# A change to a kernel

A Trainium2 kernel in Tile for eight cores. Each change is traced through the code before it is run; then its result is given, and at the end why.

## The inputs

From the reference program:

~~~python
D_MODEL = 1024
BATCH = 1
SEQ = 2048
DEPTH = 1
DEC_BATCH = 1
DEC_SEQ = 1024
PAST_LEN = 128
MIX_WIDTH = D_MODEL
FOURIER_WIDTH = MIX_WIDTH // 2
FOURIER_GROUP_DIM = 128
FOURIER_GROUPS = FOURIER_WIDTH // FOURIER_GROUP_DIM
SGU_WIDTH = MIX_WIDTH - FOURIER_WIDTH
SGU_HEAD_DIM = 128
SGU_HEADS = SGU_WIDTH // SGU_HEAD_DIM
CHUNK = 128
IN_COLS = FOURIER_WIDTH + 2 * SGU_WIDTH
D_FF = 2816
CONV_WIDTH = 3
EPS = 1e-6
kernel_name = "fnet_gmlp_hybrid_encoder"
_drawn_inputs = setup_float32
def setup_float32(seed: int = 0) -> dict:
    key = jax.random.key(0)
    ks = jax.random.split(key, 16)
    f32 = jnp.float32
    nrm = lambda k, shp, sc: jax.random.normal(k, shp, f32) * sc
    gain = lambda k, shp: 1.0 + 0.05 * jax.random.normal(k, shp, f32)
    return {
        "x_prompt": jax.random.normal(ks[0], (BATCH, SEQ, D_MODEL), f32),
        "x_sample": jax.random.normal(ks[1], (DEC_BATCH, DEC_SEQ, D_MODEL), f32),
        "pre_mix_norm": gain(ks[2], (DEPTH, D_MODEL)),
        "w_in": nrm(ks[3], (DEPTH, D_MODEL, IN_COLS), D_MODEL ** -0.5),
        "sgu_norm": gain(ks[4], (DEPTH, SGU_HEADS, SGU_HEAD_DIM)),
        "w_spatial": nrm(ks[5], (DEPTH, SGU_HEADS, CHUNK, CHUNK), CHUNK ** -0.5),
        "b_spatial": nrm(ks[6], (DEPTH, SGU_HEADS, CHUNK), 0.02),
        "w_out": nrm(ks[7], (DEPTH, MIX_WIDTH, D_MODEL), MIX_WIDTH ** -0.5),
        "post_mix_norm": gain(ks[8], (DEPTH, D_MODEL)),
        "pre_ffn_norm": gain(ks[9], (DEPTH, D_MODEL)),
        "w_up": nrm(ks[10], (DEPTH, D_MODEL, 2 * D_FF), D_MODEL ** -0.5),
        "conv_w": nrm(ks[11], (DEPTH, CONV_WIDTH, 2 * D_FF), CONV_WIDTH ** -0.5),
        "conv_b": nrm(ks[12], (DEPTH, 2 * D_FF), 0.02),
        "w_down": nrm(ks[13], (DEPTH, D_FF, D_MODEL), D_FF ** -0.5),
        "post_ffn_norm": gain(ks[14], (DEPTH, D_MODEL)),
    }
def setup_float32(seed=0):
    import zlib
    import numpy as np
    out = dict(_drawn_inputs(seed))
    spreads = {}
    factors = {'b_spatial': 4.877, 'conv_b': 3.523}
    for name, (base, spread) in spreads.items():
        noise = np.random.default_rng([zlib.crc32(name.encode()), seed]).standard_normal(out[name].shape)
        drawn = base * np.exp(spread * noise) if base else spread * noise
        out[name] = __import__('jax').numpy.asarray(drawn.astype(out[name].dtype))
    for name, factor in factors.items():
        out[name] = (out[name] * factor).astype(out[name].dtype)
    return out
def setup_inputs():
    return {k: jnp.asarray(v).astype(jnp.bfloat16) for k, v in setup_float32(0).items()}
~~~

## The kernel

This version passes the check below.

~~~python
import ml_dtypes
import numpy as np
import concourse.bass as bass
import concourse.tile as tile
from concourse import mybir
from concourse.libnrt import (
    TRN2_NUM_CORES_PER_NODE,
    PhysicalAddress,
    get_dma_mask_from_physical,
    logical_to_physical_core_id,
)
BF = mybir.dt.bfloat16
F32 = mybir.dt.float32
ALU = mybir.AluOpType
ACTF = mybir.ActivationFunctionType
AX = mybir.AxisListType
GROUPS = [list(range(8))]
D = 1024
FF = 2816
NT = FF // 128
EPS = 1e-6
def _route_to_first(arm):
    lg = arm.logical % TRN2_NUM_CORES_PER_NODE
    rank = lg % 8
    dst = logical_to_physical_core_id(lg - rank, arm.node_id_4 & 1, trn_type="TRN2")
    return rank, PhysicalAddress.from_phys(dst), get_dma_mask_from_physical(arm.pa.phys, dst)
def input_shard_spec():
    return {"x_sample": (None, ("core_a", "core_b", "hbm"), None)}
def _tables():
    c = np.arange(128)
    ev = ((c % 2) == 0) / np.sqrt(128)
    od = ((c % 2) == 1) / np.sqrt(128)
    d = np.arange(1, 64)
    ta = np.cos(2 * np.pi * np.outer(c, d) / 128) / np.sqrt(128)
    tb = np.sin(2 * np.pi * np.outer(c, d) / 128) / np.sqrt(128)
    evs = np.concatenate([ev[:, None], ta], axis=1)
    half = np.concatenate([od[:, None], np.zeros((128, 63))], axis=1)
    tch = np.concatenate([evs, od[:, None], tb, evs, evs, half, half], axis=1)
    out = np.zeros((8, 128, 2, 1544), np.float64)
    p = np.arange(128)
    for i in range(8):
        kp = 128 * i + np.arange(129)
        ks = 128 * i + np.concatenate([np.arange(0, 128, 2), np.arange(1, 128, 2)])
        for r in range(8):
            tp = 128 * r + 1 + p
            ang = 2 * np.pi * ((tp[:, None] * kp[None, :]) % 2048) / 2048
            w = np.where(tp == 1024, 0.5, 1.0)[:, None] / np.sqrt(2048)
            cols = slice(129 * r, 129 * r + 129)
            out[i, :, 0, cols] = np.cos(ang) * w
            out[i, :, 1, cols] = -np.sin(ang) * w
        for r in range(4):
            ts = 128 * r + p
            ang = 2 * np.pi * ((ts[:, None] * ks[None, :]) % 1024) / 1024
            cols = slice(1032 + 128 * r, 1160 + 128 * r)
            out[i, :, 0, cols] = np.cos(ang) / np.sqrt(1024)
            out[i, :, 1, cols] = -np.sin(ang) / np.sqrt(1024)
    bf = ml_dtypes.bfloat16
    pr = np.zeros((128, 2), np.uint32)
    for ct in range(2):
        g, s = 2 * ct + p // 64, p % 64
        pr[:, ct] = 128 * g + np.where(s == 0, 64, 128 - s)
    sgn = np.where(p % 64 == 0, 1.0, -1.0).astype(np.float32)[:, None]
    sel = np.zeros((128, 2, 128))
    for g in range(4):
        sel[g, g // 2, 64 * (g % 2)] = 1
    return tch.astype(bf), out.reshape(8, 128, 2 * 1544).astype(bf), pr, sgn, sel.astype(bf)
CS, CB, CA = 0, 1, 2
ORDER = (CA, CB, CS)
COL = {CS: 0, CB: 128, CA: 256}
def kernel(tc, ins, outs):
    with tc.manual_schedule():
        _kernel(tc, ins, outs)
def _kernel(tc, ins, outs):
    nc = tc.nc
    xp, xs = ins["x_prompt"], ins["x_sample"]
    tch_np, tab_np, pr_np, sgn_np, sel_np = _tables()
    tch_d = nc.inline_tensor(tch_np, name="dft_channel_table")
    tab_d = nc.inline_tensor(tab_np, name="dft_token_table")
    idn_d = nc.inline_tensor(np.eye(128).astype(ml_dtypes.bfloat16), name="identity_table")
    pr_d = nc.inline_tensor(pr_np, name="pair_rows")
    sel_d = nc.inline_tensor(sel_np, name="slot64_rows")
    sgn_d = nc.inline_tensor(sgn_np, name="mirror_sign")
    from contextlib import ExitStack
    with ExitStack() as top:
        const = top.enter_context(tc.sbuf_pool(name="const", bufs=1))
        work = top.enter_context(tc.sbuf_pool(name="work", bufs=2))
        psum = top.enter_context(tc.psum_pool(name="psum", bufs=1))
        wpool = top.enter_context(tc.sbuf_pool(name="wup", bufs=4))
        early = ExitStack()
        epool = early.enter_context(tc.sbuf_pool(name="early", bufs=1))
        def bank(tag="m"):
            return psum.tile([128, 512], F32, name="ps" + tag, tag=tag, bufs=6 if tag == "m" else 2)
        def tpt(k=8):
            return psum.tile([128, k, 128], BF, name="tp", tag="t", bufs=2)
        nc.scalar.preload_act_table(ACTF.Gelu_apprx_tanh)
        idn = const.tile([128, 128], BF, name="idn")
        nc.scalar.dma_start(out=idn[:], in_=idn_d[:, :])
        x_t = [const.tile([128, D], BF, name=f"x{c}") for c in range(3)]
        nc.sync.dma_start(out=x_t[CS][:], in_=xs[0, :, :])
        grow = epool.tile([8, 128], BF, name="grow")
        nc.sync.dma_start(out=grow[:], in_=ins["pre_mix_norm"][0].rearrange("(k p) -> k p", p=128))
        w_in = epool.tile([128, 8, 1536], BF, name="w_in")
        w_in_v = ins["w_in"][0].rearrange("(k p) c -> p k c", p=128)
        x_e = epool.tile([2, D], BF, name="x_e")
        nc.scalar.dma_start(out=w_in[:, :, 0:256], in_=w_in_v[:, :, 0:256])
        nc.scalar.dma_start(out=x_e[1:2, :], in_=xp[0, 0:1, :])
        zero = epool.tile([128, 512], BF, name="zero")
        nc.vector.memset(zero[:], 0.0)
        pid = nc.sync.partition_id()
        pid_v = nc.vector.partition_id()
        nc.sync.dma_start(out=x_e[0:1, :], in_=xp[0, bass.ds((pid + 1) * 128, 1), :])
        nc.sync.dma_start(out=x_t[CA][:], in_=xp[0, bass.ds(pid * 128, 128), :])
        nc.sync.dma_start(out=x_t[CB][:], in_=xp[0, bass.ds((15 - pid) * 128, 128), :])
        nc.sync.dma_start(out=w_in[:, :, 256:512], in_=w_in_v[:, :, 256:512])
        tch = const.tile([128, 384], BF, name="tch")
        nc.sync.dma_start(out=tch[:], in_=tch_d[:, :])
        nc.sync.dma_start(out=w_in[:, :, 1024:1536], in_=w_in_v[:, :, 1024:1536])
        nc.sync.dma_start(out=w_in[:, :, 512:1024], in_=w_in_v[:, :, 512:1024])
        idx = [epool.tile([128, 1], mybir.dt.uint32, name=f"idx{ct}") for ct in range(2)]
        sel = const.tile([128, 2, 128], BF, name="sel")
        nc.sync.dma_start(out=sel[:], in_=sel_d[:, :, :])
        for ct in range(2):
            nc.sync.dma_start(out=idx[ct][:], in_=pr_d[:, ct : ct + 1])
        def bcast(eng, name, ap, n):
            t = const.tile([128, n], BF, name=name)
            eng.dma_start(out=t[:], in_=ap.partition_broadcast(128))
            return t
        nhalf = const.tile([128, 4], F32, name="nhalf")
        nc.gpsimd.memset(nhalf[:], -0.5)
        onef = const.tile([128, 128], F32, name="onef")
        nc.gpsimd.memset(onef[:], 1.0)
        y0 = epool.tile([128, 4], F32, name="y0")
        srow = epool.tile([128, 128], BF, name="srow")
        nc.gpsimd.memset(srow[:], 0.0)
        rows = epool.tile([128, 2, 128], BF, name="rows")
        nc.gpsimd.memset(rows[:], 0.0)
        y64 = epool.tile([128, 16, 128], BF, name="y64")
        nc.gpsimd.memset(y64[:], 0.0)
        hall = const.tile([128, 10, 48], BF, name="hall")
        nc.vector.memset(hall[:, 0, :], 0.0)
        nc.vector.memset(hall[:, 9, :], 0.0)
        pw = bank()
        def spin(n, cols=512):
            for _ in range(n):
                nc.tensor.matmul(pw[:, :cols], lhsT=zero[:, 0:128], rhs=zero[:, :cols], start=True, stop=True)
        spin(5)
        spin(1, 256)
        def rstd_of(ms, rows_=128):
            e = work.tile([128, 4], F32, name="mse", tag="mse", bufs=4)
            nc.gpsimd.tensor_scalar(e[:rows_, :1], ms, EPS, None, op0=ALU.add)
            r = work.tile([128, 4], F32, name="rstd", tag="rstd", bufs=8)
            nc.gpsimd.tensor_tensor(r[:rows_, :1], e[:rows_, :1], nhalf[:rows_, :1], ALU.pow)
            return r
        def sumsq_act(src, n=128):
            junk = work.tile([128, D], BF, name="junk", tag="junk", bufs=2)
            ms = work.tile([128, 1], F32, name="ms", tag="ms", bufs=8)
            nc.scalar.activation(junk[:n, :], src, ACTF.Square, scale=1.0 / 32.0, accum_out=ms[:n, :])
            return ms
        hT = epool.tile([128, 8, 386], BF, name="hT")
        g1T = const.tile([128, 8], F32, name="g1T")
        pg = psum.tile([128, 8, 128], BF, name="pg", tag="m", bufs=6)
        nc.tensor.transpose(pg[:, 0, 0:8], grow[:], idn[:8, :8])
        nc.vector.tensor_copy(g1T[:], pg[:, 0, 0:8])
        def raw_T(src, n):
            tp = tpt()
            for k in range(8):
                nc.tensor.transpose(tp[:, k, :n], src[:n, k * 128 : (k + 1) * 128], idn[:n, :n])
            return tp
        def raw_evac(tp, n, col, k0=0, w=4):
            t0 = 0 if n == 128 and col == COL[CS] else k0
            nc.vector.tensor_tensor(
                hT[:, k0 : k0 + w, col : col + n], tp[:, t0 : t0 + w, :n],
                g1T[:, k0 : k0 + w].unsqueeze(2).to_broadcast([128, w, n]), ALU.mult,
            )
        pr_ps = bank()
        rbc = epool.tile([128, 386], F32, name="rbc")
        rstd = {}
        def diag(ms, n, key, eng, r=None):
            r = r or rstd_of(ms[:n, :], n)
            rstd[key] = r
            dg = work.tile([128, 128], F32, name="dg", tag="dg", bufs=3)
            if eng is nc.scalar:
                nc.scalar.activation(dg[:n, :n], idn[:n, :n], ACTF.Copy, scale=r[:n, 0:1])
            else:
                nc.vector.tensor_scalar(dg[:n, :n], idn[:n, :n], r[:n, 0:1], None, op0=ALU.mult)
            return dg
        def row_bcast(dg, n, col):
            nc.tensor.matmul(pr_ps[:, col : col + n], lhsT=onef[:n, :], rhs=dg[:n, :n], start=True, stop=True)
        def z_mm(g, dst, c0, n):
            for k in range(8):
                nc.tensor.matmul(
                    dst, lhsT=w_in[:, k, g * 128 : (g + 1) * 128], rhs=hT[:, k, c0 : c0 + n],
                    start=(k == 0), stop=(k == 7),
                )
        pzs = [bank() for _ in range(2)]
        zA = [bank() for _ in range(2)]
        zB = [bank() for _ in range(2)]
        zAs = [work.tile([128, 2, 129], BF, name="zAs", tag="zAs", bufs=2) for _ in range(2)]
        zBs = [work.tile([128, 2, 128], BF, name="zBs", tag="zBs", bufs=2) for _ in range(2)]
        zE = epool.tile([128, 4, 128], BF, name="zE")
        zO = epool.tile([128, 4, 128], BF, name="zO")
        zS = epool.tile([128, 4, 128], BF, name="zS")
        def z_pair(gp, which):
            for gl in range(2):
                if which == CA:
                    z_mm(2 * gp + gl, zA[gp][:, gl * 129 : gl * 129 + 129], 257, 129)
                else:
                    z_mm(2 * gp + gl, zB[gp][:, gl * 128 : gl * 128 + 128], 128, 128)
        def fold_a(gp):
            nc.vector.tensor_tensor(
                zAs[gp][:], zA[gp][:, 0:258].rearrange("p (g t) -> p g t", g=2),
                rbc[:, 257:386].unsqueeze(1).to_broadcast([128, 2, 129]), ALU.mult,
            )
        def fold_b(gp):
            gs = slice(2 * gp, 2 * gp + 2)
            nc.vector.tensor_tensor(
                zBs[gp][:], zB[gp][:, 0:256].rearrange("p (g t) -> p g t", g=2),
                rbc[:, 128:256].unsqueeze(1).to_broadcast([128, 2, 128]), ALU.mult,
            )
            nc.vector.tensor_tensor(zE[:, gs, :], zAs[gp][:, :, 0:128], zBs[gp][:, :, 127::-1], ALU.add)
            nc.vector.tensor_tensor(zO[:, gs, :], zAs[gp][:, :, 0:128], zBs[gp][:, :, 127::-1], ALU.subtract)
        def z_s(gp, gls=(0, 1)):
            for gl in gls:
                z_mm(2 * gp + gl, pzs[gp][:, gl * 128 : gl * 128 + 128], 0, 128)
        def scale_s(gp):
            nc.vector.tensor_tensor(
                zS[:, 2 * gp : 2 * gp + 2, :], pzs[gp][:, 0:256].rearrange("p (g t) -> p g t", g=2),
                rbc[:, 0:128].unsqueeze(1).to_broadcast([128, 2, 128]), ALU.mult,
            )
        tp_s = [tpt() for _ in range(2)]
        for k in range(8):
            nc.tensor.transpose(tp_s[k // 4][:, k % 4, :], x_t[CS][:, k * 128 : (k + 1) * 128], idn[:])
        ms_s = sumsq_act(x_t[CS][:])
        for i in range(2):
            raw_evac(tp_s[i], 128, COL[CS], 4 * i)
        spin(1)
        spin(1, 384)
        dg_s = diag(ms_s, 128, CS, nc.scalar)
        z_s(0, (0,))
        for k in range(8):
            nc.tensor.transpose(pg[:, k, 0:2], x_e[:, k * 128 : (k + 1) * 128], idn[:2, :2])
        sqe = epool.tile([128, 8, 2], F32, name="sqe")
        nc.scalar.activation(sqe[:], pg[:, :, 0:2], ACTF.Square, scale=1.0 / 32.0)
        raw_evac(pg, 2, 384, 0, 8)
        tp_a = raw_T(x_t[CA], 128)
        raw_evac(tp_a, 128, COL[CA], 0)
        ms_a = sumsq_act(x_t[CA][:])
        z_s(0, (1,))
        raw_evac(tp_a, 128, COL[CA], 4)
        tp_b = raw_T(x_t[CB], 128)
        ms_b = sumsq_act(x_t[CB][:])
        nc.tensor.matmul(
            pr_ps[:, 400:416], lhsT=onef[:], rhs=sqe[:].rearrange("p k e -> p (k e)"), start=True, stop=True
        )
        row_bcast(dg_s, 128, COL[CS])
        nc.scalar.copy(rbc[:, 0:128], pr_ps[:, 0:128])
        me = epool.tile([128, 4], F32, name="me")
        nc.vector.tensor_reduce(me[:, 0:2], pr_ps[:, 400:416].rearrange("p (k e) -> p e k", e=2), AX.X, ALU.add)
        raw_evac(tp_b, 128, COL[CB], 0)
        raw_evac(tp_b, 128, COL[CB], 4)
        dg_a = diag(ms_a, 128, CA, nc.scalar)
        r_b = rstd_of(ms_b[:])
        nc.gpsimd.tensor_scalar(me[:, 2:4], me[:, 0:2], EPS, None, op0=ALU.add)
        nc.gpsimd.tensor_tensor(rbc[:, 384:386], me[:, 2:4], nhalf[:, 0:2], ALU.pow)
        z_pair(0, CA)
        dg_b = diag(ms_b, 128, CB, nc.scalar, r_b)
        z_pair(1, CA)
        row_bcast(dg_a, 128, COL[CA])
        row_bcast(dg_b, 128, COL[CB])
        nc.scalar.copy(rbc[:, 128:384], pr_ps[:, 128:384])
        fold_a(0)
        fold_a(1)
        scale_s(0)
        z_pair(0, CB)
        fold_b(0)
        z_pair(1, CB)
        fold_b(1)
        z_s(1)
        scale_s(1)
        py0 = bank("t")
        for j in range(2):
            for gp in range(2):
                nc.tensor.matmul(
                    py0[:, 4 * j + 2 * gp : 4 * j + 2 * gp + 2], lhsT=tch[:, 128 + 128 * j : 256 + 128 * j],
                    rhs=zAs[gp][:, :, 128], start=True, stop=True,
                )
        ymine = epool.tile([128, 2, 512], BF, name="ymine")
        def chan(py, se, so):
            for g in range(4):
                nc.tensor.matmul(py[:, 64 * g : 64 * g + 64], lhsT=se[:, g, :], rhs=tch[:, 0:64], start=True, stop=True)
                nc.tensor.matmul(
                    py[:, 256 + 64 * g : 257 + 64 * g], lhsT=se[:, g, :], rhs=tch[:, 64:65], start=True, stop=True
                )
                nc.tensor.matmul(
                    py[:, 257 + 64 * g : 320 + 64 * g], lhsT=so[:, g, :], rhs=tch[:, 65:128], start=True, stop=True
                )
        pyp = bank("t")
        chan(pyp, zE, zO)
        nc.scalar.copy(ymine[:, 0, :], pyp[:])
        for j in range(2):
            ps = slice(64 * j, 64 * j + 64)
            nc.scalar.mul(y0[ps, :], py0[ps, j:8:2], 1.0 / np.sqrt(2048.0))
        pys = bank()
        chan(pys, zS, zS)
        last_y = nc.vector.tensor_copy(ymine[:, 1, :], pys[:])
        yall = epool.tile([128, 8, 1024], BF, name="yall")
        with tc.collective(replica_groups=GROUPS, shared_outs=[yall[:]], sems=1) as cc:
            inc = cc.remote_dma_broadcast_einops(
                yall[:], ymine[:].rearrange("p a f -> p (a f)"), remote_sem=cc.sems[0], repeat="R p f -> S p R f"
            )
            cc.wait_inc(cc.sems[0], inc, acquire=[yall[:]])
        wsp = epool.tile([128, 4, 128], BF, name="wsp")
        nc.sync.dma_start(out=wsp[:], in_=ins["w_spatial"][0].rearrange("h p q -> p h q"))
        nc.sync.dma_start(out=srow[0:4, :], in_=ins["sgu_norm"][0])
        bsp = bcast(nc.sync, "bsp", ins["b_spatial"][0].rearrange("h p -> (h p)"), 512)
        for j in range(4):
            src = ins["conv_w"][0, j] if j < 3 else ins["conv_b"][0]
            nc.sync.dma_start(
                out=rows[44 * (j % 2) : 44 * (j % 2) + 44, j // 2, :], in_=src.rearrange("(t p) -> t p", p=128)
            )
        sgn = epool.tile([128, 1], F32, name="sgn")
        nc.sync.dma_start(out=sgn[:], in_=sgn_d[:, :])
        tab = epool.tile([128, 2, 1544], BF, name="tab")
        for a in range(2):
            ld = nc.sync.dma_start(
                out=tab[:, a, :],
                in_=tab_d[bass.ds(pid, 1), :, a * 1544 : a * 1544 + 1544].rearrange("o p f -> (o p) f"),
            )
            if a == 0:
                tc.add_manual_dep(
                    ld.ins, last_y.ins.name,
                    mybir.DependencyInfo(mybir.DependencyClass.Sync, mybir.DependencyReason.DATA),
                    reason="loads follow the exchange",
                )
        wo = ins["w_out"][0]
        woP = epool.tile([128, 2, D], BF, name="woP")
        woQ = epool.tile([128, 2, D], BF, name="woQ")
        woA = epool.tile([128, 2, D], BF, name="woA")
        for g in range(4):
            ct, p0 = g // 2, 64 * (g % 2)
            nc.sync.dma_start(out=woP[p0 : p0 + 64, ct, :], in_=wo[128 * g : 128 * g + 64, :])
        for ct in range(2):
            nc.gpsimd.indirect_dma_start(
                woQ[:, ct, :], None, wo[:, :], bass.IndirectOffsetOnAxis(ap=idx[ct][:, 0:1], axis=0)
            )
        wo_g = epool.tile([128, 4, D], BF, name="wo_g")
        nc.sync.dma_start(out=wo_g[:], in_=wo[512:1024, :].rearrange("(h p) n -> p h n", p=128))
        g2 = bcast(nc.sync, "g2", ins["post_mix_norm"][0], D)
        g3 = bcast(nc.sync, "g3", ins["pre_ffn_norm"][0], D)
        wup_v = ins["w_up"][0].rearrange("(k p) c -> p k c", p=128)
        wup = {}
        def load_up(i):
            wg = wpool.tile([128, 8, 256], BF, name="wg", tag="wg")
            wu = wpool.tile([128, 8, 256], BF, name="wu", tag="wu")
            nc.sync.dma_start(out=wg[:], in_=wup_v[:, :, i * 256 : i * 256 + 256])
            nc.sync.dma_start(out=wu[:], in_=wup_v[:, :, FF + i * 256 : FF + i * 256 + 256])
            wup[i] = (wg, wu)
        for i in range(4):
            load_up(i)
        g4 = bcast(nc.sync, "g4", ins["post_ffn_norm"][0], D)
        vn = {}
        def v_norm1(c, pv):
            v = work.tile([128, 512], BF, name="v", tag="v", bufs=3)
            nc.scalar.activation(v[:], pv[:], ACTF.Gelu_apprx_tanh, scale=rstd[c][:, 0:1])
            sq = work.tile([128, 4, 128], BF, name="sq", tag="sq", bufs=2)
            v4 = v[:].rearrange("p (h c) -> p h c", h=4)
            nc.vector.tensor_tensor(sq[:], v4, v4, ALU.mult)
            ms4 = work.tile([128, 4], F32, name="ms4", tag="ms4", bufs=2)
            nc.vector.tensor_reduce(ms4[:], sq[:], AX.X, ALU.add)
            m4 = work.tile([128, 4], F32, name="m4", tag="m4", bufs=3)
            nc.vector.tensor_scalar(m4[:], ms4[:], 1.0 / 128.0, EPS, op0=ALU.mult, op1=ALU.add)
            r = work.tile([128, 4], F32, name="rstd4", tag="rstd4", bufs=3)
            nc.gpsimd.tensor_tensor(r[:], m4[:], nhalf[:], ALU.pow)
            return v4, r
        def v_norm2(c, v4, r):
            vnc = epool.tile([128, 4, 128], BF, name=f"vn{c}")
            nc.vector.tensor_tensor(vnc[:], v4, r[:].unsqueeze(2).to_broadcast([128, 4, 128]), ALU.mult)
            vn[c] = vnc
        ypm = epool.tile([128, 2, 4, 512], BF, name="ypm")
        def sample_sum(eng, e, r):
            eng.tensor_tensor(
                ypm[:, e, r : r + 2, :], yall[:, r : r + 2, 512:1024], yall[:, r + 4 : r + 6, 512:1024],
                ALU.subtract if e else ALU.add,
            )
        vs = {}
        prev = None
        for c in (CS, CA, CB):
            pv = bank()
            for k in range(8):
                nc.tensor.matmul(
                    pv[:], lhsT=hT[:, k, c * 128 : (c + 1) * 128], rhs=w_in[:, k, 1024:1536],
                    start=(k == 0), stop=(k == 7),
                )
            if c == CB:
                ysl = yall[:, :, 256:512:64]
                nc.gpsimd.tensor_copy(y64[:, 0:8, 0:4], ysl)
                nc.gpsimd.memset(ysl, 0.0)
            vs[c] = v_norm1(c, pv)
            if prev is not None:
                v_norm2(prev, *vs[prev])
            prev = c
        sample_sum(nc.gpsimd, 0, 0)
        sample_sum(nc.gpsimd, 1, 2)
        uT = epool.tile([128, 4, 384], BF, name="uT")
        gT = epool.tile([128, 4, 384], BF, name="gT")
        fT = epool.tile([128, 4, 384], BF, name="fT")
        def gate(h):
            ps = bank()
            for c in range(3):
                nc.tensor.matmul(
                    ps[:, c * 128 : (c + 1) * 128], lhsT=vn[c][:, h, :], rhs=wspT[:, h, :], start=True, stop=True
                )
            t = work.tile([128, 3, 128], BF, name="svt", tag="svt", bufs=2)
            nc.vector.scalar_tensor_tensor(
                t[:], ps[:, 0:384].rearrange("p (c q) -> p c q", c=3), sg[:, h : h + 1],
                bsp[:, h * 128 : (h + 1) * 128].unsqueeze(1).to_broadcast([128, 3, 128]), ALU.mult, ALU.add,
            )
            nc.vector.tensor_tensor(gT[:, h, :], t[:].rearrange("p c q -> p (c q)"), uT[:, h, :], ALU.mult)
        for h in range(4):
            pu = bank()
            for k in range(8):
                nc.tensor.matmul(
                    pu[:, 0:384], lhsT=w_in[:, k, 512 + h * 128 : 640 + h * 128], rhs=hT[:, k, 0:384],
                    start=(k == 0), stop=(k == 7),
                )
            us = work.tile([128, 384], F32, name="us", tag="us", bufs=2)
            nc.vector.tensor_tensor(us[:], pu[:, 0:384], rbc[:, 0:384], ALU.mult)
            nc.scalar.activation(uT[:, h, :], us[:], ACTF.Gelu_apprx_tanh)
            if h == 2:
                sample_sum(nc.vector, 1, 0)
                ysm = ypm[:, :, :, 256:512:64]
                nc.gpsimd.tensor_copy(y64[:, 8:16, 0:4].rearrange("p (e r) g -> p e r g", e=2), ysm)
                nc.gpsimd.memset(ysm, 0.0)
            if h == 1:
                v_norm2(CB, *vs[CB])
                sample_sum(nc.vector, 0, 2)
                ptw = tpt()
                wspT = epool.tile([128, 4, 128], BF, name="wspT")
                for j in range(4):
                    nc.tensor.transpose(ptw[:, j, :], wsp[:, j, :], idn[:])
                nc.tensor.transpose(ptw[:, 4, :], srow[:], idn[:])
                sg = const.tile([128, 4], F32, name="sg")
                nc.scalar.copy(sg[:], ptw[:, 4, :4])
                nc.scalar.copy(wspT[:], ptw[:, 0:4, :])
        p64 = epool.tile([128, 260], BF, name="p64")
        def dft_64(sample):
            pf = bank("t")
            if sample:
                for e in range(2):
                    for r in range(4):
                        c0 = 1032 + 128 * r + 64 * e
                        nc.tensor.matmul(
                            pf[:, 64 * e : 64 * e + 64], lhsT=y64[:, 8 + 4 * e + r, :], rhs=tab[:, 0, c0 : c0 + 64],
                            start=(r == 0), stop=(r == 3),
                        )
                nc.scalar.copy(p64[:, 132:260], pf[:, 0:128])
            else:
                for r in range(8):
                    nc.tensor.matmul(
                        pf[:, 0:129], lhsT=y64[:, r, :], rhs=tab[:, 0, 129 * r : 129 * r + 129],
                        start=(r == 0), stop=(r == 7),
                    )
                nc.scalar.copy(p64[:, 0:129], pf[:, 0:129])
        def dft_p(ct):
            pf = bank()
            cols = slice(ct * 128, ct * 128 + 128)
            odd = ct >= 2
            for r in range(8):
                nc.tensor.matmul(
                    pf[:, 0:129], lhsT=yall[:, r, cols], rhs=tab[:, int(odd), 129 * r : 129 * r + 129],
                    start=(r == 0), stop=(r == 7 and not odd),
                )
            if odd:
                nc.tensor.matmul(pf[:, 0:129], lhsT=sel[:, ct - 2, :], rhs=p64[:, 0:129], start=False, stop=True)
            mir = fT[:, ct, 128:256]
            b = y0[:, ct : ct + 1]
            nc.scalar.activation(fT[:, ct, 256:384], pf[:, 0:128], ACTF.Identity, bias=b)
            if odd:
                nc.scalar.activation(mir, pf[:, 128:0:-1], ACTF.Identity, bias=b, scale=sgn[:, 0:1])
            else:
                nc.scalar.activation(mir, pf[:, 128:0:-1], ACTF.Identity, bias=b)
        def dft_s(half):
            pf = bank()
            for ct in (2 * half, 2 * half + 1):
                for e in range(2):
                    dst = pf[:, (ct % 2) * 128 + 64 * e : (ct % 2) * 128 + 64 * e + 64]
                    for r in range(4):
                        c0 = 1032 + 128 * r + 64 * e
                        nc.tensor.matmul(
                            dst, lhsT=ypm[:, e, r, ct * 128 : ct * 128 + 128], rhs=tab[:, half, c0 : c0 + 64],
                            start=(r == 0), stop=(r == 3 and not half),
                        )
                    if half:
                        nc.tensor.matmul(
                            dst, lhsT=sel[:, ct - 2, :], rhs=p64[:, 132 + 64 * e : 196 + 64 * e], start=False, stop=True
                        )
            dst = fT[:, 2 * half : 2 * half + 2, 0:128].rearrange("p c (k e) -> p c e k", e=2)
            src = pf[:, 0:256].rearrange("p (c e k) -> p c e k", c=2, e=2)
            nc.scalar.copy(dst, src)
        gate(0)
        gate(1)
        dft_64(False)
        dft_p(0)
        gate(2)
        gate(3)
        dft_p(1)
        dft_64(True)
        dft_p(2)
        dft_p(3)
        nc.vector.tensor_tensor(woA[:, 0, :], woP[:, 0, :], woQ[:, 0, :], ALU.add)
        nc.vector.tensor_tensor(woA[:, 1, :], woP[:, 1, :], woQ[:, 1, :], ALU.add)
        woB = epool.tile([128, 2, D], BF, name="woB")
        nc.gpsimd.tensor_tensor(woB[:, 0, :], woP[:, 0, :], woQ[:, 0, :], ALU.subtract)
        nc.gpsimd.tensor_tensor(woB[:, 1, :], woP[:, 1, :], woQ[:, 1, :], ALU.subtract)
        dft_s(0)
        dft_s(1)
        ptv = tpt()
        cw = const.tile([128, 4, 44], F32, name="cw")
        for j in range(2):
            nc.tensor.transpose(ptv[:, j, :], rows[:, j, :], idn[:])
        nc.scalar.copy(cw[:].rearrange("p (a b) t -> p a (b t)", a=2), ptv[:, 0:2, :88])
        h2T = const.tile([128, 8, 3, 130], BF, name="h2T")
        x2 = {}
        H = (slice(0, 512), slice(512, 1024))
        class Chain:
            def __init__(self, c):
                self.c = c
                self.pm = [None, None]
                self.ms = work.tile([128, 2], F32, name="ms2", tag="ms2", bufs=4)
                self.t = work.tile([128, D], BF, name="mt", tag="mt", bufs=2)
            def out(self, half):
                c = self.c
                self.pm[half] = pm = bank()
                hs = H[half]
                for h in range(4):
                    nc.tensor.matmul(
                        pm[:], lhsT=gT[:, h, c * 128 : (c + 1) * 128], rhs=wo_g[:, h, hs], start=(h == 0), stop=False
                    )
                for ct in range(4):
                    w = woA[:, ct, hs] if ct < 2 else woB[:, ct - 2, hs]
                    nc.tensor.matmul(
                        pm[:], lhsT=fT[:, ct, c * 128 : (c + 1) * 128], rhs=w, start=False, stop=(ct == 3)
                    )
            def sq(self, half):
                junk = work.tile([128, D], BF, name="junk", tag="junk", bufs=2)
                nc.scalar.activation(
                    junk[:, 0:512], self.pm[half][:], ACTF.Square, scale=1.0 / 32.0,
                    accum_out=self.ms[:, half : half + 1],
                )
            def mul(self, half, a=0, b=512):
                hs = slice(512 * half + a, 512 * half + b)
                nc.vector.tensor_tensor(self.t[:, hs], self.pm[half][:, a:b], g2[:, hs], ALU.mult)
            def rs(self):
                e = work.tile([128, 4], F32, name="mse", tag="mse", bufs=4)
                nc.gpsimd.tensor_scalar(e[:, :1], self.ms[:, 0:1], self.ms[:, 1:2], EPS, op0=ALU.add, op1=ALU.add)
                r = work.tile([128, 4], F32, name="rstd", tag="rstd", bufs=8)
                nc.gpsimd.tensor_tensor(r[:, :1], e[:, :1], nhalf[:, :1], ALU.pow)
                self.r = r
            def add(self, half):
                c, hs = self.c, H[half]
                if half == 0:
                    self.x2 = x2[c] = const.tile([128, D], BF, name=f"x2_{c}")
                    self.ms = work.tile([128, 2], F32, name="ms2", tag="ms2", bufs=4)
                nc.vector.scalar_tensor_tensor(
                    self.x2[:, hs], self.t[:, hs], self.r[:, 0:1], x_t[c][:, hs], ALU.mult, ALU.add
                )
            def add_sq(self, half):
                junk = work.tile([128, D], BF, name="junk", tag="junk", bufs=2)
                nc.scalar.activation(
                    junk[:, 0:512], self.x2[:, H[half]], ACTF.Square, scale=1.0 / 32.0,
                    accum_out=self.ms[:, half : half + 1],
                )
            def gain(self):
                self.xg = work.tile([128, D], BF, name="xg", tag="xg", bufs=2)
                nc.vector.tensor_tensor(self.xg[:], self.x2[:], g3[:], ALU.mult)
            def res(self):
                for half in range(2):
                    self.add(half)
                    self.add_sq(half)
                self.gain()
            def nrm(self):
                self.h = work.tile([128, D], BF, name="h", tag="h", bufs=2)
                for hs in H:
                    nc.vector.tensor_scalar(self.h[:, hs], self.xg[:, hs], self.r[:, 0:1], None, op0=ALU.mult)
            def tpose(self, halves=(0, 1)):
                c = self.c
                for half in halves:
                    tp = tpt(4)
                    for k in range(4):
                        kk = 4 * half + k
                        nc.tensor.transpose(tp[:, k, :], self.h[:, kk * 128 : (kk + 1) * 128], idn[:])
                    dst = h2T[:, 4 * half : 4 * half + 4, c, 1:129]
                    if half:
                        nc.vector.tensor_copy(dst, tp[:])
                    else:
                        nc.scalar.copy(dst, tp[:])
        actT = lpool = None
        pairs = {}
        def new_pair(t, tag="m"):
            pairs[t] = (bank(tag)[:, 0:390], bank(tag)[:, 0:390])
        def up_mm(t, s, out, rhs):
            wt = wup[t // 2][s]
            tl = t % 2
            for k in range(8):
                nc.tensor.matmul(
                    out, lhsT=wt[:, k, tl * 128 : tl * 128 + 128], rhs=rhs(k), start=(k == 0), stop=(k == 7)
                )
        def up_chunk(t, c, gates=(0, 1)):
            for s in gates:
                up_mm(t, s, pairs[t][s][:, c * 130 + 1 : c * 130 + 129], lambda k: h2T[:, k, c, 1:129])
        def up_halo(t):
            for s in range(2):
                o = pairs[t][s].rearrange("p (c f) -> p c f", c=3)[:, :, 0:130:129]
                up_mm(t, s, o, lambda k: h2T[:, k, :, 0:130:129])
        def up_all(t):
            for s in range(2):
                up_mm(t, s, pairs[t][s], lambda k: h2T[:, k, :, :].rearrange("p c f -> p (c f)"))
        def conv(t):
            res = []
            for s in range(2):
                a3 = pairs[t][s].rearrange("p (c f) -> p c f", c=3)
                j = s * NT + t
                t1 = lpool.tile([128, 3, 128], F32, name="t1", tag="t1", bufs=3)
                nc.scalar.activation(
                    t1[:], a3[:, :, 1:129], ACTF.Identity, bias=cw[:, 3, j : j + 1], scale=cw[:, 1, j : j + 1]
                )
                t2 = lpool.tile([128, 3, 128], F32, name="t2", tag="t2", bufs=3)
                nc.vector.scalar_tensor_tensor(t2[:], a3[:, :, 0:128], cw[:, 0, j : j + 1], t1[:], ALU.mult, ALU.add)
                t3 = lpool.tile([128, 384], BF, name="t3", tag="t3", bufs=4)
                nc.vector.scalar_tensor_tensor(
                    t3[:].rearrange("p (c f) -> p c f", c=3), a3[:, :, 2:130], cw[:, 2, j : j + 1], t2[:],
                    ALU.mult, ALU.add,
                )
                res.append(t3)
            gl = lpool.tile([128, 384], BF, name="gl", tag="gl", bufs=3)
            nc.scalar.activation(gl[:], res[0][:], ACTF.Gelu_apprx_tanh)
            nc.gpsimd.tensor_tensor(actT[:, t, :], gl[:], res[1][:], ALU.mult)
        c1, c2, c3 = ORDER
        k1, k2, k3 = Chain(c1), Chain(c2), Chain(c3)
        k1.out(0)
        k1.sq(0)
        k1.mul(0)
        k1.out(1)
        k1.sq(1)
        k1.mul(1)
        k1.rs()
        k2.out(0)
        k1.res()
        k2.sq(0)
        k1.rs()
        k2.mul(0)
        k1.nrm()
        k2.out(1)
        k2.sq(1)
        k2.mul(1)
        k2.rs()
        k3.out(0)
        k3.sq(0)
        k1.tpose()
        k2.res()
        k2.rs()
        k3.mul(0)
        k3.out(1)
        k3.sq(1)
        k3.mul(1, 0, 256)
        k2.nrm()
        k3.mul(1, 256, 512)
        k3.rs()
        new_pair(0)
        new_pair(1)
        new_pair(2)
        up_chunk(0, c1)
        up_chunk(1, c1)
        k3.add(0)
        k2.tpose()
        k3.add_sq(0)
        k3.add(1)
        k3.add_sq(1)
        k3.gain()
        k3.rs()
        k3.nrm()
        up_chunk(2, c1)
        up_chunk(0, c2)
        up_chunk(1, c2)
        up_chunk(2, c2, (0,))
        k3.tpose()
        up_chunk(2, c2, (1,))
        halo = const.tile([128, 8, 3, 2], BF, name="halo")
        nc.vector.tensor_copy(halo[:], h2T[:, :, :, 1:129:127])
        h9 = hall[:, 9, :].rearrange("p (k c e) -> p k c e", k=8, c=3)
        nc.vector.tensor_copy(h9[:, :, CA, 0:1], halo[:, :, CB, 0:1])
        nc.vector.tensor_copy(h9[:, :, CB, 1:2], halo[:, :, CA, 1:2])
        hmid = hall[:, 1:9, :]
        with tc.collective(replica_groups=GROUPS, shared_outs=[hmid], sems=1) as cc:
            inc = cc.remote_dma_broadcast_einops(
                hmid, halo[:].rearrange("p k c e -> p (k c e)"), remote_sem=cc.sems[0], repeat="R p f -> S p R f"
            )
            cc.wait_inc(cc.sems[0], inc, acquire=[hmid])
        left = hall[:, bass.ds(pid_v, 1), :].rearrange("p o (k c e) -> p (o k) c e", k=8, c=3)
        right = hall[:, bass.ds(pid_v + 2, 1), :].rearrange("p o (k c e) -> p (o k) c e", k=8, c=3)
        for c in (CS, CA):
            nc.vector.tensor_copy(h2T[:, :, c, 0:1], left[:, :, c, 1:2])
            nc.vector.tensor_copy(h2T[:, :, c, 129:130], right[:, :, c, 0:1])
        nc.vector.tensor_copy(h2T[:, :, CB, 129:130], left[:, :, CB, 0:1])
        nc.vector.tensor_copy(h2T[:, :, CB, 0:1], right[:, :, CB, 1:2])
        early.close()
        late = ExitStack()
        lpool = late.enter_context(tc.sbuf_pool(name="late", bufs=1, reuse_waits="tile"))
        wdn = lpool.tile([128, NT, D], BF, name="wdn")
        wdn_v = ins["w_down"][0].rearrange("(t p) n -> p t n", p=128)
        actT = lpool.tile([128, NT, 384], BF, name="actT")
        x2s = lpool.tile([96, 512], BF, name="x2s")
        g4s = lpool.tile([96, 512], BF, name="g4s")
        nc.sync.dma_start(out=x2s[:], in_=x2[c3][80:128, :])
        nc.sync.dma_start(out=g4s[:], in_=ins["post_ffn_norm"][0].partition_broadcast(48))
        sqs = [lpool.tile([128, 2, 128], BF, name=f"sqs{i}") for i in range(4)]
        raws = [lpool.tile([128, 2, 128], BF, name=f"raws{i}") for i in range(4)]
        for tile_ in sqs + raws:
            nc.gpsimd.memset(tile_[:], 0.0)
        oneb = const.tile([128, 1], BF, name="oneb")
        nc.vector.memset(oneb[:], 1.0)
        epst = const.tile([128, 1], F32, name="epst")
        nc.vector.memset(epst[:], EPS)
        for t in range(3):
            up_chunk(t, c3)
        new_pair(3, "t")
        up_halo(0)
        conv(0)
        up_halo(1)
        conv(1)
        up_halo(2)
        conv(2)
        up_all(3)
        conv(3)
        for t in range(4, NT):
            if t % 2 == 0:
                i = t // 2 + 2
                if i < NT // 2:
                    load_up(i)
                i = t // 2 - 2
                if i < 9:
                    nc.sync.dma_start(out=wdn[:, 2 * i : 2 * i + 2, :], in_=wdn_v[:, 2 * i : 2 * i + 2, :])
                if i == 8:
                    nc.sync.dma_start(out=wdn[:, 18:22, :], in_=wdn_v[:, 18:22, :])
            new_pair(t)
            up_all(t)
            conv(t)
        nc.scalar.preload_act_table(ACTF.Sqrt)
        def down_chunk(n, c):
            pd = [bank() for _ in H]
            cg = work.tile([128, D], BF, name="mt", tag="mt", bufs=2)
            ms = work.tile([128, 2], F32, name="ms2", tag="ms2", bufs=4)
            def down(i, t):
                nc.tensor.matmul(
                    pd[i][:], lhsT=actT[:, t, c * 128 : (c + 1) * 128], rhs=wdn[:, t, H[i]],
                    start=(t == 0), stop=(t == NT - 1),
                )
            def post(i):
                junk = work.tile([128, D], BF, name="junk", tag="junk", bufs=2)
                nc.scalar.activation(
                    junk[:, 0:512], pd[i][:], ACTF.Square, scale=1.0 / 32.0, accum_out=ms[:, i : i + 1]
                )
                nc.vector.tensor_tensor(cg[:, H[i]], pd[i][:], g4[:, H[i]], ALU.mult)
            late_t = 2 if n == 0 else 0
            for i in range(2):
                for t in range(NT - late_t):
                    down(i, t)
                if not late_t:
                    post(i)
            if late_t:
                for i in range(2):
                    for t in range(NT - late_t, NT):
                        down(i, t)
                    post(i)
            e = work.tile([128, 4], F32, name="mse", tag="mse", bufs=4)
            nc.vector.tensor_scalar(e[:, :1], ms[:, 0:1], EPS, None, op0=ALU.add)
            sd = work.tile([128, 1], F32, name="sd", tag="sd", bufs=2)
            nc.scalar.activation(sd[:], ms[:, 1:2], ACTF.Sqrt, bias=e[:, 0:1], scale=1.0)
            r = work.tile([128, 4], F32, name="rstd", tag="rstd", bufs=8)
            nc.vector.reciprocal(r[:, 0:1], sd[:])
            yt = lpool.tile([128, D], BF, name="yt", tag="yt", bufs=2)
            for hs in H:
                nc.vector.scalar_tensor_tensor(yt[:, hs], cg[:, hs], r[:, 0:1], x2[c][:, hs], ALU.mult, ALU.add)
            return yt
        class Sub:
            def __init__(self, s):
                self.s = s
                self.t0, self.n = ((0, 80), (80, 48))[s]
                self.rows = 80 if s == 0 else 96
                self.pd = {}
                if s == 0:
                    self.cg = work.tile([128, D], BF, name="mt", tag="mt", bufs=2)
                else:
                    self.cg = work.tile([128, 512], BF, name="cgs", tag="cgs", bufs=1)
            def mm(self, q, b):
                s, n = self.s, self.n
                k0 = ORDER[2] * 128 + self.t0
                last = q == 3
                if b == 0 or last:
                    pd = bank()
                    self.pd.setdefault(q, pd)
                else:
                    pd = self.pd[q]
                n0 = 128 * (q + 4 * b)
                for t in range(NT):
                    nc.tensor.matmul(
                        pd[:, n * b : n * b + n], lhsT=wdn[:, t, n0 : n0 + 128], rhs=actT[:, t, k0 : k0 + n],
                        start=(t == 0), stop=(t == NT - 1),
                    )
                if b == 0 and not last:
                    return
                bs = slice(b if last else 0, b + 1)
                nb = bs.stop - bs.start
                src = pd[:, n * bs.start : n * bs.stop].rearrange("p (b t) -> p b t", b=nb)
                sq, raw = sqs[q][:, bs], raws[q]
                if s == 0:
                    nc.scalar.activation(sq[:, :, 0:n], src, ACTF.Square, scale=1.0 / 32.0)
                    nc.scalar.activation(raw[:, bs, 0:n], src, ACTF.Copy)
                else:
                    nc.scalar.activation(
                        sq[:, :, 0:96].rearrange("p b (t h) -> p b t h", h=2),
                        src.unsqueeze(3).to_broadcast([128, nb, n, 2]), ACTF.Square, scale=1.0 / 32.0,
                    )
                    nc.scalar.activation(raw[:, 0, 0:96].rearrange("p (t b) -> p b t", b=2)[:, bs], src, ACTF.Copy)
            def fin(self, q):
                s, m = self.s, self.rows
                pms = self.pd[0][:, 256:257]
                for k in range(2):
                    nc.tensor.matmul(
                        pms, lhsT=sqs[q][:, k, :], rhs=oneb[:, 0:1],
                        start=(q == 0 and k == 0), stop=(q == 3 and k == 1),
                    )
                if q == 3:
                    self.sd = work.tile([128, 1], F32, name="sd", tag="sd", bufs=2)
                    nc.scalar.activation(self.sd[0:m], pms[0:m], ACTF.Sqrt, bias=epst[0:m, 0:1], scale=1.0)
                if s == 0:
                    tp = tpt(2)
                    for k in range(2):
                        nc.tensor.transpose(tp[:, k, :], raws[q][:, k, :], idn[:])
                    def part(x):
                        return x[0:m, :].rearrange("p (h q c) -> p h q c", h=2, q=4)[:, :, q, :]
                    nc.vector.tensor_tensor(part(self.cg), tp[0:m, :, :], part(g4), ALU.mult)
                else:
                    tp = tpt(1)
                    nc.tensor.transpose(tp[:, 0, :], raws[q][:, 0, :], idn[:])
                    cs = slice(128 * q, 128 * q + 128)
                    nc.vector.tensor_tensor(self.cg[0:m, cs], tp[0:m, 0, :], g4s[:, cs], ALU.mult)
            def norm(self):
                m = self.rows
                r = work.tile([128, 4], F32, name="rstd", tag="rstd", bufs=8)
                nc.vector.reciprocal(r[0:m, 0:1], self.sd[0:m])
                if self.s == 0:
                    yt, parts, x = lpool.tile([128, D], BF, name="yt", tag="yt", bufs=2), H2, x2[ORDER[2]]
                else:
                    yt, parts, x = lpool.tile([128, 512], BF, name="yts"), P2, x2s
                for hs in parts:
                    nc.vector.scalar_tensor_tensor(
                        yt[0:m, hs], self.cg[0:m, hs], r[0:m, 0:1], x[0:m, hs], ALU.mult, ALU.add
                    )
                return yt[0:m, :]
        P2 = (slice(0, 256), slice(256, 512))
        H2 = (slice(0, 512), slice(512, D))
        def dst_rows(c, r, n=1):
            o, b = (outs[1], r) if c == CS else (outs[0], r if c == CA else 15 - r)
            return o[0, 128 * b : 128 * (b + n), :]
        y0w = [wpool.tile([128, 2, D], BF, name="yo0", tag="wu") for _ in range(4)]
        yo1 = lpool.tile([128, 8, D], BF, name="yo1")
        yw = [wpool.tile([128, 2, D], BF, name="yo2", tag="wg") for _ in range(4)]
        ys = [work.tile([128, D], BF, name=k, tag=k, bufs=2) for k in ("xg", "h") for _ in range(2)]
        shared = [y[:] for y in y0w + [yo1] + yw + ys]
        def slot(u, i, cs):
            if u == 0:
                return y0w[i][:, :, cs]
            if u == 1:
                return yo1[:, 2 * i : 2 * i + 2, cs]
            if u == 2:
                return yw[i][0:80, :, cs]
            return ys[i][0:96, :].rearrange("p (r c) -> p r c", r=2)[:, :, cs]
        def place(u, r):
            return 1 - r % 2 if u < 2 and ORDER[u] == CB else r % 2
        def dst_sub(u, r, cs, n=1):
            v = outs[1][0, 128 * r : 128 * (r + n), :].rearrange("(r t) c -> r t c", r=n)
            if u == 2:
                v = v[:, 0:80, :].rearrange("r t c -> t r c")
            else:
                v = v[:, 80:128, :].rearrange("r t (h c) -> (t h) r c", h=2)
            return v[:, :, cs]
        r1, r23, r45, r67 = (1,), (2, 3), (4, 5), (6, 7)
        whole = (slice(0, D),)
        groups = [[(r1 + r23 + r45 + r67, whole)], [(r45 + r67, H2[:1]), (r1 + r23, H2), (r45 + r67, H2[1:])]]
        groups += [groups[1], [(g, P2) for g in (r1, r45, r23, r67)]]
        pieces = [whole, H2, H2, P2]
        def deliver(cc, u, yt, gs):
            c = ORDER[min(u, 2)]
            engines = [mybir.EngineType.Pool, mybir.EngineType.SP]
            for arm in tc.SwitchCoreId(engines, n=2 * TRN2_NUM_CORES_PER_NODE):
                rank, to, mask = _route_to_first(arm)
                if rank:
                    for hs in pieces[u]:
                        for g, ps, sem in gs:
                            if rank in g and hs in ps:
                                cc.remote_dma(
                                    slot(u, rank // 2, hs)[:, place(u, rank), :], yt[:, hs], remote_sem=sem, pid=to.pnc,
                                    routing_id=to.rid, dma_engine_mask=mask,
                                )
                    continue
                if u == 0:
                    cc.wait_entry_barrier(synchronizes=shared)
                lg = arm.logical % TRN2_NUM_CORES_PER_NODE
                nc.sync.dma_start(out=dst_rows(c, 0) if u < 2 else dst_sub(u, 0, slice(0, D if u == 2 else 512))[:, 0, :], in_=yt[:])
                for g, ps, sem in gs:
                    total = 0
                    for peer in g:
                        pa = logical_to_physical_core_id(lg + peer, arm.node_id_4 & 1, trn_type="TRN2")
                        total += len(ps) * bin(get_dma_mask_from_physical(pa, arm.pa.phys)).count("1")
                    two = sorted({r // 2 for r in g})
                    hs = slice(ps[0].start, ps[-1].stop)
                    bufs = [slot(u, i, hs) for i in two]
                    cc.wait_inc(sem, total, acquire=bufs)
                    for i in two:
                        src = slot(u, i, hs)
                        if u >= 2:
                            if i == 0:
                                nc.sync.dma_start(out=dst_sub(u, 1, hs)[:, 0, :], in_=src[:, 1, :])
                            else:
                                nc.sync.dma_start(out=dst_sub(u, 2 * i, hs, 2), in_=src)
                        elif i == 0:
                            nc.sync.dma_start(out=dst_rows(c, 1)[:, hs], in_=src[:, place(u, 1), :])
                        else:
                            r = 2 * i + (1 if c == CB else 0)
                            nc.sync.dma_start(
                                out=dst_rows(c, r, 2)[:, hs].rearrange("(r p) f -> p r f", p=128), in_=src
                            )
        with tc.collective(replica_groups=GROUPS, shared_outs=shared, sems=sum(len(g) for g in groups)) as cc:
            sems = iter(cc.sems)
            units = [[(g, ps, next(sems)) for g, ps in gs] for gs in groups]
            for u in range(2):
                deliver(cc, u, down_chunk(u, ORDER[u]), units[u])
            sub = [Sub(s) for s in range(2)]
            turn = [(s, q) for s in range(2) for q in range(4)]
            after = {2: (0,), 4: (1,), 6: (2,), 8: (3,), 11: (4,), 13: (5,), 15: (6, 7)}
            for i, (s, q) in enumerate(turn):
                for b in range(2):
                    sub[s].mm(q, b)
                    for sp, qp in (turn[j] for j in after.get(2 * i + b, ())):
                        sub[sp].fin(qp)
                        if qp == 3:
                            yt = sub[sp].norm()
                            deliver(cc, 2 + sp, yt, units[2 + sp])
                            if sp == 0:
                                nc.gpsimd.memset(yt[0:1, 0:1], 0.0)
        late.close()
~~~

## The check

Each version is built for the chip and then run in the instruction-level simulator with its race detector on. The run must end, and the outputs must be finite and agree with the reference within bounds. A version can fail by a data race, a semaphore race, a deadlock, NaN or inf, wrong values, a read of memory that it has not written, or a refusal by the build. The simulator fills memory that was never written with NaN and refuses most reads of bytes that still belong to an earlier tile. Tile gives a tile its slot at its first write; tiles of one tag take their slots in the order in which the code first writes them, while other ready work may be reordered; a deadlock over slots is found when the kernel is built. The race detector takes semaphore waits and drains, with what follows from them, as order. Queue order serves between TensorE's matmuls and transposes, except in the row-tile case below; on another engine it does not order a compute instruction's write after an earlier compute instruction's read, whatever the distance. It also counts as data races, when nothing orders them, two engines on one PSUM bank and 32-partition quadrant, reads included; two matmuls from different row tiles of one tiling mode into one bank and quadrant; and two Pool instructions in which different Q7 cores both read or both write the same 16 partitions, the cores being counted from each operand's start partition. A wait on an engine's compute instruction covers its earlier compute instructions. Most reads of SBUF or PSUM bytes last written under another tensor's name are refused, padding included.

## Change 1, to the kernel above

~~~diff
--- before.py
+++ after.py
@@ -888,7 +888,7 @@
         r1, r23, r45, r67 = (1,), (2, 3), (4, 5), (6, 7)
         whole = (slice(0, D),)
         groups = [[(r1 + r23 + r45 + r67, whole)], [(r45 + r67, H2[:1]), (r1 + r23, H2), (r45 + r67, H2[1:])]]
-        groups += [groups[1], [(g, P2) for g in (r1, r45, r23, r67)]]
+        groups += [groups[1], [(g, P2[i:i+1]) for i in range(2) for g in ((7,), (6,))]+[(g, P2) for g in (r1, r45, r23)]]
         pieces = [whole, H2, H2, P2]
         def deliver(cc, u, yt, gs):
             c = ORDER[min(u, 2)]
@@ -917,7 +917,7 @@
                     hs = slice(ps[0].start, ps[-1].stop)
                     bufs = [slot(u, i, hs) for i in two]
                     cc.wait_inc(sem, total, acquire=bufs)
-                    for i in two:
+                    for i in (two if g != (7,) else ()):
                         src = slot(u, i, hs)
                         if u >= 2:
                             if i == 0:
~~~

### Trace

**Step 1. The hunks.**
- Hunk 1 rewrites the fourth entry of `groups` (unit 3, the 48-token tail). It held four groups over `P2`; it now holds seven: (7,) and (6,) on `P2[0:1]`, (7,) and (6,) on `P2[1:2]`, then r1, r45 and r23 on all of `P2`. It touches the semaphore count, the wait totals and the `bufs` column ranges.
- Hunk 2 makes the output-store loop empty when `g == (7,)`. It touches only the stores from `slot(u, 3, hs)`.

No pool tag, tile or PSUM bank changes.

**Step 2. Names and semaphore count.** `P2 = (slice(0, 256), slice(256, 512))` stands above `groups`, so `P2[i:i+1]` is a one-element tuple. The comprehension puts i outermost: (7,)/cols 0:256, (6,)/0:256, (7,)/256:512, (6,)/256:512. `sems=sum(len(g) for g in groups)` gives 1+3+3+7 = 14, where it was 11. `next(sems)` is drawn 14 times, so the iterator suffices. The Trainium skill's overview page gives 256 hardware semaphores per core; three more is little, though how many the builder leaves free is not printed.

**Step 3. Senders, unit 3.** `pieces[3]` is P2.
- Rank 7, hs = 0:256: `rank in g and hs in ps` holds only for group 0. For hs = 256:512 it holds only for group 2. That makes two sends on two semaphores.
- Rank 6: groups 1 and 3, likewise.
- Rank 1: group 4 for both pieces, two sends on one semaphore. Rank 4 uses group 5 and rank 2 uses group 6 in the same way.

Slices compare by value, so each piece matches exactly once. Every column of every rank is sent once.

**Step 4. Totals at rank 0.** Could a wait expect more or less than arrives? `total += len(ps) * bin(...).count("1")`. Group 0 gives 1 × mask bits of peer 7, and rank 7 sends one piece there. Group 1 gives 1 × the bits of peer 6, one piece. r1 gives 2 × bits for two pieces; r45 gives 2 × the bits of both peers, four sends. Every total equals its increments. Each new semaphore has one sender, one transfer and one wait, so no partial sum from two transfers in flight can satisfy it, the trap which the Trainium skill's DMA page describes for shared semaphores.

**Step 5. Stores at rank 0.** Does any store read rank 7's half before it lands?
- Group 0: `two` = [3], hs = 0:256, wait on sem 0, loop empty.
- Group 1: `two` = [3], wait on sem 1, then `dst_sub(u, 6, hs, 2)` from `slot(3, 3, 0:256)`, shape [96, 2, 256]. `place` puts rank 6 at r=0 and rank 7 at r=1. Both waits precede this store in program order.
- Groups 2 and 3 repeat that for 256:512.

Destination rows 768:1024, tokens 80:128, are viewed [96, 2, 512] and cut to 256 columns; the shapes match. The two stores cover disjoint columns, together the former single store. r1, r45 and r23 store blocks 1, 4–5 and 2–3; the own block is stored first. All eight blocks are written.

**Step 6. The double acquire.** Group 0 acquires `slot(3, 3, 0:256)`, both r halves, while rank 6's write may still be in flight. Is that a race? The (7,) iteration issues no access of its own to those bytes; its loop is `()`. Group 1 acquires the same bytes again after sem 1, and the reader follows that acquire. The later wait comes after the first on the queue that runs them, and a wait on an instruction covers earlier ones, so the store inherits both arrivals. Whether the acquire itself counts as an access in the checker is not printed; that leaves a residual doubt.

**Step 7. Does `g != (7,)` catch another unit?** Units 0 to 2 use r1+r23+r45+r67, r45+r67 and r1+r23; none equals (7,). Nothing else loses its store.

**Step 8. Hang.** Rank 0 waits for 7, 6, 1, 4–5 and 2–3 in turn. Senders in `deliver` wait on no signal that a later store at rank 0 raises, and each arrives unconditionally. The new order can delay stores but closes no cycle. `ys[3]` keeps its own bytes throughout, and the entry barrier still synchronizes `shared`.

**Step 9. Weighing.** Counts, shapes and coverage agree. The riskiest new access is the store of rank 7's half under group (6,), closed by the earlier `cc.wait_inc(sem, total, acquire=bufs)` of group (7,). The remaining risk is the first acquire overlapping rank 6's landing write, which would show as a data race. The forecast is a pass.

Verdict before the run: it passes the check (chance of passing: 80 in 100).

### Result

The version passed the check.

## Why change 1 passed

A near version failed with a data race:

~~~text
concourse.bass_interp.WorkerRaceCondition: Worker process crashed during simulation: 1 (exit code 1)
Worker 1 raised bass_rust.RaceCondition: Multi-core race on h_1890: prior op issued by core 6, current op issued by core 0 (detected on core 0)
READ(h_1890) without proper synchronization with prior op WRITE(h_1890) that updates collective_10_88 to 8, but this READ only waited on collective_10_88 >= 0. The current op is SDMA packets on HWDGE queue of SP (qSPDynamicHW) engines 0,1,2,3,4,5,6,7,8,9,10,11,12,13,14,15 (#84 on engine 0).
[cut]
~~~

From that version to this one:

~~~diff
--- before.py
+++ after.py
@@ -918,5 +918,5 @@
                     bufs = [slot(u, i, hs) for i in two]
                     cc.wait_inc(sem, total, acquire=bufs)
-                    for i in two:
+                    for i in (two if g != (7,) else ()):
                         src = slot(u, i, hs)
                         if u >= 2:
~~~

The dangerous place is the store from `slot(u, 3, hs)` in unit 3. `slot` returns `[0:96]` viewed with both r halves, rank 6 at r=0 and rank 7 at r=1, yet each new group names only one of those ranks.

The near version kept `for i in two:`, so the (7,) iteration also stored both halves. Only rank 7's semaphore had been declared by then. The message says just that: the prior WRITE was by core 6, core 0's READ was an SP-queue DMA, and that READ "only waited on collective_10_88 >= 0", while core 6's write raises it to 8. The message names no source line, but the code leaves one pair: core 6 writes remotely into a tile named `h` only through `slot(3, 3, hs)`, which is `ys[3]`, and the only store of it that precedes the acquire for rank 6's semaphore is the one under (7,).

`for i in (two if g != (7,) else ())` removes the early read. What remains is the store under (6,). By default `cc.wait_inc(sem, total, acquire=bufs)` executes nothing; it makes this core's later accesses of the acquired buffers wait for the count. The (7,) and (6,) iterations both acquire the same two-rank buffer, so the (6,) store waits for both counts. Each (7,) precedes its (6,) in `groups`, for both column halves. The loop is the only place that skips; (7,) occurs in no other unit.

On a chip. No chip run of this version is shown, and a pass in the simulator leaves that open.

The trace in hindsight. The forecast was right. Steps 5 and 6 decided it: the (7,) iteration reads nothing, and the (6,) store comes after both acquires.

Step 6 gives a wrong reason: "The later wait comes after the first on the queue that runs them, and a wait on an instruction covers earlier ones". `cc.wait_inc` executes nothing on any queue by default; the store waits for both counts because `bufs` under (7,) and under (6,) are the same bytes. Step 8 repeats the error in "Rank 0 waits for 7, 6, 1, 4–5 and 2–3 in turn": the calls hold nothing, the (7,) iterations wait for nothing, and the stores that read the acquired buffers wait. Its conclusion, that no cycle closes, stands.

Step 6's open doubt, whether the acquire itself counts as an access, is settled for the checker: the double acquire raised no race. The counts hold on recounting: 1+3+3+7 = 14 semaphores against 11, and rows 768:1024 for two blocks from 6.

To carry over. When one group of arrivals is split over several semaphores, check that every read of the shared buffer comes after an acquire of those bytes for each semaphore whose sender writes them.
